# A change to a kernel

A Trainium2 kernel in raw Bass. Each change is traced through the code before it is run; then its result is given, and at the end why.

## The inputs

From the reference program:

~~~python
D_MODEL = 1024
BATCH = 1
SEQ = 512
DEPTH = 2
CONV_CH = D_MODEL // 2
CONV_WIDTH = 31
SGU_CH = D_MODEL // 2
SGU_GROUPS = 8
SGU_GROUP_CH = SGU_CH // SGU_GROUPS
SGU_CHUNK = 128
EVEN_IN = 2 * CONV_CH + 2 * SGU_CH
ATTN_GROUPS = ((128, 1), (512, 4), (2048, 16))
N_ATTN_GROUPS = len(ATTN_GROUPS)
HEADS_PER_GROUP = 8
HEAD_DIM = 128
ATTN_WIDTH = HEADS_PER_GROUP * HEAD_DIM
ODD_IN = N_ATTN_GROUPS * 3 * ATTN_WIDTH
ATTN_BLOCK = 128
ROT_DIM = HEAD_DIM // 4
ROPE_THETA = 500000.0
FFN_HIDDEN = ((-(-8 * D_MODEL // 3) + 255) // 256) * 256
N_EVEN = (DEPTH + 1) // 2
N_ODD = DEPTH // 2
DN_ALPHA = (2.0 * DEPTH) ** 0.25
DN_BETA = (8.0 * DEPTH) ** -0.25
LN_EPS = 1e-5
kernel_name = 'hybrid_conv_sgu_dilated_attn_deepnorm'
_drawn_inputs = setup_inputs
def setup_inputs(seed: int = 0) -> dict:
    key = jax.random.key(seed)
    ks = jax.random.split(key, 20)
    f32 = jnp.float32
    def nrm(k, shape, scale):
        return jax.random.normal(k, shape, f32) * scale
    x = jax.random.normal(ks[0], (BATCH, SEQ, D_MODEL), f32)
    positions = jnp.broadcast_to(jnp.arange(SEQ, dtype=jnp.int32), (BATCH, SEQ))
    ev_w_in = nrm(ks[1], (N_EVEN, D_MODEL, EVEN_IN), D_MODEL ** -0.5)
    ev_conv_w = nrm(ks[2], (N_EVEN, CONV_WIDTH, CONV_CH), CONV_WIDTH ** -0.5)
    ev_conv_b = nrm(ks[3], (N_EVEN, CONV_CH), 0.02)
    ev_conv_ln_g = 1.0 + nrm(ks[4], (N_EVEN, CONV_CH), 0.05)
    ev_conv_ln_b = nrm(ks[5], (N_EVEN, CONV_CH), 0.02)
    ev_sgu_ln_g = 1.0 + nrm(ks[6], (N_EVEN, SGU_CH), 0.05)
    ev_sgu_ln_b = nrm(ks[7], (N_EVEN, SGU_CH), 0.02)
    ev_w_spatial = nrm(ks[8], (N_EVEN, SGU_GROUPS, SGU_CHUNK, SGU_CHUNK), SGU_CHUNK ** -0.5)
    ev_b_spatial = 1.0 + nrm(ks[9], (N_EVEN, SGU_GROUPS, SGU_CHUNK), 0.1)
    ev_w_out = nrm(ks[10], (N_EVEN, CONV_CH + SGU_CH, D_MODEL), DN_BETA * (CONV_CH + SGU_CH) ** -0.5)
    od_w_qkv = nrm(ks[11], (N_ODD, D_MODEL, ODD_IN), D_MODEL ** -0.5)
    od_w_out = nrm(ks[12], (N_ODD, ATTN_WIDTH, D_MODEL), DN_BETA * ATTN_WIDTH ** -0.5)
    ffn_w_gate = nrm(ks[13], (DEPTH, D_MODEL, FFN_HIDDEN), D_MODEL ** -0.5)
    ffn_w_up = nrm(ks[14], (DEPTH, D_MODEL, FFN_HIDDEN), D_MODEL ** -0.5)
    ffn_w_down = nrm(ks[15], (DEPTH, FFN_HIDDEN, D_MODEL), DN_BETA * FFN_HIDDEN ** -0.5)
    ln_g = 1.0 + nrm(ks[16], (DEPTH, 2, D_MODEL), 0.05)
    ln_b = nrm(ks[17], (DEPTH, 2, D_MODEL), 0.02)
    return {'x': x, 'positions': positions,
            'ev_w_in': ev_w_in, 'ev_conv_w': ev_conv_w, 'ev_conv_b': ev_conv_b,
            'ev_conv_ln_g': ev_conv_ln_g, 'ev_conv_ln_b': ev_conv_ln_b,
            'ev_sgu_ln_g': ev_sgu_ln_g, 'ev_sgu_ln_b': ev_sgu_ln_b,
            'ev_w_spatial': ev_w_spatial, 'ev_b_spatial': ev_b_spatial, 'ev_w_out': ev_w_out,
            'od_w_qkv': od_w_qkv, 'od_w_out': od_w_out,
            'ffn_w_gate': ffn_w_gate, 'ffn_w_up': ffn_w_up, 'ffn_w_down': ffn_w_down,
            'ln_g': ln_g, 'ln_b': ln_b}
def setup_inputs(seed=0):
    import zlib
    import numpy as np
    out = dict(_drawn_inputs(seed))
    spreads = {}
    factors = {'ev_conv_b': 8.0,
     'ev_conv_ln_g': 6.241,
     'ev_conv_ln_b': 25.919,
     'ev_sgu_ln_g': 8.0,
     'ev_sgu_ln_b': 43.976,
     'ev_b_spatial': 3.469}
    for name, (base, spread) in spreads.items():
        noise = np.random.default_rng([zlib.crc32(name.encode()), seed]).standard_normal(out[name].shape)
        drawn = base * np.exp(spread * noise) if base else spread * noise
        out[name] = __import__('jax').numpy.asarray(drawn.astype(out[name].dtype))
    for name, factor in factors.items():
        out[name] = (out[name] * factor).astype(out[name].dtype)
    return out
~~~

## The kernel

This version passes the check below. Parts that the changes do not touch are left out, as marked.

~~~python
from contextlib import ExitStack
import numpy as np
import concourse.bass as bass
from concourse import mybir
F32 = mybir.dt.float32
F32R = mybir.dt.float32r
I32 = mybir.dt.int32
ACT = mybir.ActivationFunctionType
ALU = mybir.AluOpType
AXX = mybir.AxisListType.X
P = 128
D_MODEL = 1024
SEQ = 512
TILES = SEQ // P
# ... lines 15 to 23 left out
ROT = DH // 4
ROPE_THETA = 500000.0
NG = 3
DIL = 4
FFN = 2816
KF = FFN // P
# ... lines 30 to 32 left out
MASKED = -3.0e38
SHIFT_TILES = TILES - 1
SCALED_PARTS = 5
SLAB = 1024
RING = 4
N_IN, N_OUT, N_UP, N_DOWN, N_ATT = 16, 8, 2 * KF, KF, 72
# ... lines 39 to 41 left out
S_DOWN0 = S_UP0 + N_UP
S_ATT = S_DOWN0 + N_DOWN
# ... lines 44 to 50 stand in the diff
V_SLABS = NG * 4
TURN_SLABS = QK_SLABS + V_SLABS
BLOCKS_A = 2 * TILES - 1
BLOCKS = BLOCKS_A + 2 * TILES
PLAIN_TILES = 2
UNITS = KF - PLAIN_TILES
HALF = SEQ // 2
WARM_PRODUCTS = 10
KH = KD // 2
HT_FIRST = 3
HT_RING = 9
# ... lines 62 to 64 left out
MT = P // DIL
# ... lines 66 to 78 left out
    own = np.where(row >= col, 0.0, MASKED)
# ... lines 80 to 86 left out
    half = ROT // 2
# ... lines 88 to 91 left out
def trunk(nc, x, positions, ev_w_in, ev_conv_w, ev_conv_b, ev_conv_ln_g, ev_conv_ln_b, ev_sgu_ln_g,
# ... lines 93 to 95 left out
    with ctx:
        def sb(name, shape, dt=F32, scope=ctx):
            return scope.enter_context(nc.sbuf_tensor(name, shape, dt))
        def sem(name):
            return ctx.enter_context(nc.semaphore(name))
# ... lines 101 to 104 left out
        w_stage = [stage[:, j, :] for j in range(RING)]
        w_hi = [sb(f"w_hi{j}", [P, SLAB], F32R) for j in range(RING)]
        w_lo = [sb(f"w_lo{j}", [P, SLAB], F32R) for j in range(RING)]
# ... lines 108 to 123 left out
        pq = ctx.enter_context(nc.psum_tensor("pq", [P, 8, 512], F32))
# ... lines 125 to 140 left out
        with ExitStack() as s:
            ht = sb("ht", [P, KF, SEQ], F32, s)
            hr_hi = sb("hr_hi", [P, HT_FIRST, SEQ], F32R, s)
            hr_lo = sb("hr_lo", [P, HT_FIRST, SEQ], F32R, s)
            xs_hi = sb("xs_hi", [P, 3, KH, HALF], F32R, s)
            xs_lo = sb("xs_lo", [P, 3, KH, HALF], F32R, s)
            sums = sb("sums", [P, 3, SEQ], F32, s)
            gate = sb("gate", [P, 2, SEQ], F32, s)
# ... lines 149 to 152 left out
            def ht_rows(k):
                slot = k % HT_RING
                if slot < HT_FIRST:
                    return hr_hi[:, slot, :], hr_lo[:, slot, :]
# ... lines 157 to 162 stand in the diff
            pos_i = ones[:, :].bitcast(I32)
        with ExitStack() as s:
# ... lines 165 to 180 left out
            m_den = sb("m_den", [P, QUAD, TILES], F32, s)
# ... lines 182 to 187 stand in the diff
        w_loaded = [sem(f"w_loaded{j}") for j in range(RING)]
        w_hi_ready = sem("w_hi_ready")
        w_lo_ready = sem("w_lo_ready")
        w_used = sem("w_used")
# ... lines 192 to 234 left out
        acc_done = sem("acc_done")
# ... lines 236 to 261 left out
        s12_lo_set = sem("s12_lo_set")
        s3_lo_set = sem("s3_lo_set")
        d_lo_set = sem("d_lo_set")
        a1_used = sem("a1_used")
        s12_used = sem("s12_used")
        s3_used = sem("s3_used")
        p3_done = sem("p3_done")
        d_used = sem("d_used")
# ... lines 270 to 277 left out
        gate_set = sem("gate_set")
# ... lines 279 to 284 stand in the diff
        near_done = sem("near_done")
# ... lines 286 to 321 left out
        def plain(slab):
            return slab - sum(min(max(slab - up - RING, 0), N_UP - RING) for up in (S_UP0, S_UP1))
# ... lines 324 to 369 left out
        def head_rows(head):
            t_hi, t_lo = (ot_hi, ot_lo) if head < QUAD else (xt_hi, xt_lo)
# ... lines 372 to 374 left out
        class Link:
            def __init__(self, eng, which):
                self.eng, self.sem, self.n = eng, which, 0
            def mark(self, ins):
                ins.then_inc(self.sem, 1)
                self.n = self.n + 1
# ... lines 381 to 386 stand in the diff
            def cols(w, c):
# ... lines 388 to 390 left out
            def rows(w, k):
                return chunks(w)[:, k:k + 1, :]
# ... lines 393 to 404 left out
            if S_ATT <= slab < S_OUT1:
                turn, n = divmod(slab - S_ATT, TURN_SLABS)
                if n < QK_SLABS:
                    return cols(od_w_qkv[0], (n // 2 % NG * 3 + n % 2) * HEADS + turn * QUAD + n // (2 * NG))
                g, a = divmod(n - QK_SLABS, 4)
                return square(od_w_qkv[0], 2 * a, (g * 3 + 2) * HEADS * DH + turn * QUAD * DH)
            if S_DOWN0 <= slab < S_ATT:
# ... lines 412 to 419 stand in the diff
            def load_view(slab, turns, view):
                slot = slab % RING
                behind_units = [(up // S_UP1, slab - up - N_UP) for up in (S_UP0, S_UP1)
                                if up + N_UP <= slab < up + N_UP + RING]
                if behind_units:
                    layer, j = behind_units[0]
# ... lines 426 to 432 stand in the diff
            def load_ln(e, layer, which):
                if e:
                    sp.wait_ge(x_normed, 2 * SHIFT_TILES * e)
                    sp.wait_ge(x_normed_end, 2 * e)
                if e == 2:
                    sp.wait_ge(qk_set, HEADS * NG)
# ... lines 439 to 441 left out
            sp.dma_start(ident[:, :], ident_in).then_inc(ident_loaded, 16)
            for i in range(TILES):
                sp.dma_start(x_res[:, i, :], x[0, i * P:(i + 1) * P, :]).then_inc(x_loaded[i], 16)
# ... lines 445 to 465 left out
            def load_up(first, layer):
# ... lines 467 to 471 left out
                with sp.Fori(2, N_UP // RING) as t:
                    for j in range(RING):
                        slot = (first + j) % RING
# ... lines 475 to 498 stand in the diff
            for half in range(2):
                cols = slice(half * 512, (half + 1) * 512)
                sp.wait_ge(x_normed_end, 2 * 3 + half + 1)
                sp.dma_start(out[0, SHIFT_TILES * P:SEQ, cols], x_res[:, SHIFT_TILES, cols]).then_inc(out_stored, 16)
            sp.wait_ge(out_stored, 16 * (TILES + 1))
        @block.gpsimd
        def _(pool):
# ... lines 506 to 508 left out
            def split_low(slab, turns=0):
                pool.wait_ge(w_hi_ready, plain(slab) + 1 + RING * turns)
                pool.tensor_tensor(w_lo[slab % RING][:, :], w_stage[slab % RING][:, :],
                                   w_hi[slab % RING][:, :].bitcast(F32), ALU.subtract).then_inc(w_lo_ready, 1)
# ... lines 513 to 517 left out
            def norm(e, following):
                if e < 3:
                    split_low(following)
                add_shift(e, 0)
                add_shift(e, 1)
                if e < 3:
                    split_low(following + 1)
                add_shift(e, 2)
                if e < 3:
                    split_low(following + 2)
                    if e in (0, 2):
                        keep_x(e, following)
                    else:
                        split_low(following + 3)
# ... lines 532 to 559 left out
            def feed_forward(down, e):
                with pool.Fori(0, N_DOWN // RING) as t:
                    for j in range(RING):
                        split_low(down + j, t)
# ... lines 564 to 577 stand in the diff
                pe.wait_ge(w_lo_ready, plain(slab) + 1 + RING * turns)
            def columns(slab, bank, tiles=(0, TILES)):
                hi, lo = (w[slab % RING][:, :].rearrange("p (k n) -> p k n", n=P) for w in (w_hi, w_lo))
# ... lines 581 to 591 left out
            def columns_behind_norm(first, banks, e):
                pe.wait_ge(xt_set, 2 * TILES * (e + 1) + 4)
                for j, bank in enumerate(banks):
                    slab_ready(first + j)
                    columns(first + j, bank, (0, 2))
                    if j == 1:
                        turn_x(e + 1, 2)
                        turn_x(e + 1, 3)
# ... lines 600 to 611 stand in the diff
                    if e and i < SHIFT_TILES:
                        pe.wait_ge(x_normed, 2 * ((e - 1) * SHIFT_TILES + i) + half + 1)
                    elif e:
# ... lines 615 to 746 left out
            def finish_tiles(e, slab, rows):
                for j in range(3):
                    slab_ready(slab + j)
                for i in range(TILES):
                    for j, (t_hi, t_lo) in enumerate(rows):
                        last = both_halves(slab + j, t_hi, t_lo, i, False, j == 2)
                        if i == TILES - 1:
                            last.then_inc(w_used, 1)
                            if j < 2 and e < 3:
                                turn_x(e + 1, j)
                    if i < TILES - 1:
                        last.then_inc(acc_done, 1)
            for k in range(CC):
                pe.wait_ge(mixlo_set, CC + k + 1)
# ... lines 761 to 766 stand in the diff
                b11 = [t[:, 0:KH, lo_half] for t in (xt_hi, xt_lo)]
# ... lines 768 to 771 left out
                def block_product(bank, slot, half, x_block, first):
                    if slot is None:
                        hi, lo = (half_chunks(t[:, 0, 2 * half:2 * half + 2, :].rearrange("p k n -> p (k n)"))
                                  for t in (xs_hi, xs_lo))
                    else:
                        hi, lo = (half_chunks(w[(up + slot) % RING][:, half * 512:(half + 1) * 512]) for w in (w_hi, w_lo))
                    o = bank[:, lo_half]
                    for k in range(KH):
                        pe.matmul(o, hi[:, k, :], x_block[0][:, k, :], start=(first and k == 0), stop=False,
                                  skip_group_check=True)
# ... lines 782 to 830 left out
                columns(up + 3, 5).then_inc(w_used, 1)
# ... lines 832 to 843 left out
                difference(last, last % 2)
# ... lines 845 to 850 stand in the diff
                        pe.wait_ge(hid_set, done + KF - 1)
                        whole_rows(down, *ht_rows(0), first=True, banks_read=(hid_set, done + KF))
                    else:
                        whole_rows(down + k, *ht_rows(k))
                pe.wait_ge(ht_set, done + KF)
# ... lines 856 to 998 left out
        def _(act):
            def split_high(slab, turns=0):
                act.wait_ge(w_loaded[slab % RING], 16 * (slab // RING + 1) + 16 * turns)
                behind_units = [(up // S_UP1, slab - up - N_UP) for up in (S_UP0, S_UP1)
                                if up + N_UP <= slab < up + N_UP + RING]
                if behind_units:
                    layer, j = behind_units[0]
# ... lines 1006 to 1018 stand in the diff
                    if e == 1:
                        squares, values_in = ht[:, 2 * i:2 * i + 2, :], tile_banks(i)
# ... lines 1021 to 1043 left out
                def split(j):
                    if e < 3:
                        split_high(following + j)
# ... lines 1047 to 1060 stand in the diff
                root(2)
                split(1)
# ... lines 1063 to 1157 left out
            def feed_forward(layer, up, down, e):
# ... lines 1159 to 1204 left out
                def keep_q2(u, par):
                    act.wait_ge(q2_done, base + u + 1)
                    act.wait_ge(hid_set, done + u + 1)
                    act.activation(gate[:, par, 0:HALF], unit_banks(par)[1][:, 0:HALF], ACT.Copy).then_inc(q2_kept_set, 1)
                def keep_z(u, par, static=None):
# ... lines 1210 to 1212 left out
                    act.activation(z_kept[:, :], unit_banks(par)[2][:, 0:HALF], ACT.Copy).then_inc(z_kept_set, 1)
                def unit_gate(u, par):
                    act.wait_ge(c12_set, base + u + 1)
                    act.activation(gate[:, par, :], gate[:, par, :], ACT.Silu).then_inc(gate_set, 1)
                def high_ht(k):
                    act.wait_ge(hid_set, done + k + 1)
                    if k >= HT_RING:
                        act.wait_ge(w_used, plain(down + k - HT_RING) + 1)
# ... lines 1221 to 1226 stand in the diff
                    keep_q2(u + 1, 1 - par)
                    if static is None or static < UNITS - 2:
# ... lines 1229 to 1231 left out
                    if static == UNITS - 2:
# ... lines 1233 to 1239 stand in the diff
                high_a1(0, 0, 0)
                high_x(2, xs_hi[:, 1, :, :], x_v, -1.0)
# ... lines 1242 to 1246 left out
                act.wait_ge(w_used, plain(up) + RING)
# ... lines 1248 to 1253 left out
                with act.Fori(0, (UNITS - 4) // 2) as t:
                    for j in range(2):
                        unit_step(2 * t + 1 + j, 1 - j)
# ... lines 1257 to 1262 stand in the diff
                high_ht(2)
                unit_gate(last, last % 2)
                split_high(down + 3)
# ... lines 1266 to 1396 left out
        def _(dve):
            link = Link(dve, dve_link)
            def x_low(e, i):
                for half in range(2):
                    n = 2 * TILES * e + 2 * i + half + 1
                    dve.wait_ge(xt_hi_set, n)
# ... lines 1403 to 1410 stand in the diff
                summed = halves(x_res[:, i, :]) if final_tile(e, i) else banks
                link.mark(dve.scalar_tensor_tensor(out=summed, in0=halves(x_res[:, i, :]), scalar=ALPHA, in1=banks,
                                                   op0=ALU.mult, op1=ALU.subtract if e % 2 else ALU.add,
# ... lines 1414 to 1417 left out
            def norm_gain(e, i):
# ... lines 1419 to 1429 left out
                dve.scalar_tensor_tensor(out=banks, in0=banks, scalar=neg_mean[:, i:i + 1], in1=halves(norm_g[:, :]),
                                         op0=ALU.add, op1=ALU.mult).then_inc(x_gained, 1)
# ... lines 1432 to 1434 left out
            def norm_end(e, i):
# ... lines 1436 to 1439 left out
                for half in range(2):
# ... lines 1441 to 1456 stand in the diff
                norm_gain(e, 2)
                norm_scale(e, 2)
                norm_in(e, 3)
                norm_gain(e, 3)
                norm_end(e, 3)
                low(2)
                low(3)
# ... lines 1464 to 1621 left out
            def feed_forward(layer, up, e):
# ... lines 1623 to 1700 left out
                def corner_22(u, par):
# ... lines 1702 to 1704 left out
                    dve.tensor_tensor(bank_u[:, HALF:SEQ], bank_u[:, 0:HALF], z_kept[:, :], ALU.add).then_inc(c22_set, 1)
                def corner_12(u, par):
                    dve.wait_ge(p3_done, base + u + 1)
                    dve.tensor_tensor(gate[:, par, HALF:SEQ], u_kept[:, par, :], unit_banks(par)[2][:, 0:HALF], ALU.add
                                      ).then_inc(c12_set, 1)
                def unit_hidden(u, par):
                    dve.wait_ge(gate_set, done + PLAIN_TILES + u + 1)
                    dve.wait_ge(c22_set, base + u + 1)
                    dve.wait_ge(d_used, base + u + 1)
                    dve.tensor_tensor(ht[:, bass.ds(u + PLAIN_TILES, 1), :].rearrange("p a n -> p (a n)"),
                                      unit_banks(par)[0], gate[:, par, :], ALU.mult).then_inc(hid_set, 1)
                def low_ht(k):
# ... lines 1717 to 1722 stand in the diff
                    low_s12(u + 1)
# ... lines 1724 to 1729 left out
                    if more:
                        sum31(u + 2, par, None if static is None else static + 2)
# ... lines 1732 to 1738 stand in the diff
                    unit_hidden(u, par)
# ... lines 1740 to 1757 left out
                with dve.Fori(0, (UNITS - 4) // 2) as t:
                    for j in range(2):
                        unit_step(2 * t + 1 + j, 1 - j)
# ... lines 1761 to 1766 stand in the diff
                for k in range(2, KF):
                    low_ht(k)
                    if layer == 0 and k in (8, 9, 10, 11):
# ... lines 1770 to 1925 left out
~~~

## The check

Each version is built for the chip and then run in the instruction-level simulator with its race detector on. The run must end, and the outputs must be finite and agree with the reference within bounds. A version can fail by a data race, a semaphore race, a deadlock, NaN or inf, wrong values, a read of memory that it has not written, or a refusal by the build. The simulator fills memory that was never written with NaN and refuses most reads of bytes that still belong to an earlier tile. The race detector takes semaphore waits and drains, with what follows from them, as order. Queue order serves between TensorE's matmuls and transposes, except in the row-tile case below; on another engine it does not order a compute instruction's write after an earlier compute instruction's read, whatever the distance. It also counts as data races, when nothing orders them, two engines on one PSUM bank and 32-partition quadrant, reads included; two matmuls from different row tiles of one tiling mode into one bank and quadrant; and two Pool instructions in which different Q7 cores both read or both write the same 16 partitions, the cores being counted from each operand's start partition. A wait on an engine's compute instruction covers its earlier compute instructions. Most reads of SBUF or PSUM bytes last written under another tensor's name are refused, padding included.

## Change 1, to the kernel above

~~~diff
--- before.py
+++ after.py
@@ -44,7 +44,14 @@
 S_OUT1 = S_ATT + N_ATT
 S_UP1 = S_OUT1 + N_OUT
 S_DOWN1 = S_UP1 + N_UP
-N_SLABS = S_DOWN1 + N_DOWN
+PAIRS = KF // 2
+FRONT_ROWS = 2
+SUM4_SLABS = (PAIRS + 1) // 2
+S_REST = S_DOWN1 + 2 * PAIRS
+S_SUM4 = S_REST + FRONT_ROWS
+S_ROWS = S_SUM4 + SUM4_SLABS
+N_SLABS = S_ROWS + PAIRS - FRONT_ROWS
+OP_SLOTS = 4
 QUAD = 4
 TURNS = HEADS // QUAD
 QK_SLABS = QUAD * NG * 2
@@ -157,6 +164,19 @@
                 n, half = divmod(slot - HT_FIRST, 2)
                 chunks = slice(2 * half, 2 * half + 2)
                 return tuple(t[:, n, chunks, :].rearrange("p k n -> p (k n)") for t in (xs_hi, xs_lo))
+            def pair_blocks(j):
+                return ht[:, 2 * j:2 * j + 2, :].rearrange("p a (b n) -> p (a b) n", n=HALF)
+            def pair_sums(j):
+                return sums[:, :, :].rearrange("p a n -> p (a n)").rearrange("p (s b n) -> p s b n", s=2, n=HALF)[:, j % 2, :, :]
+            def op_slot(slot):
+                if slot == 0:
+                    return tuple(t[:, 0:2, :].rearrange("p a n -> p (a n)") for t in (hr_hi, hr_lo))
+                return tuple(t[:, (1, 0, 2)[slot - 1], :, :].rearrange("p k n -> p (k n)") for t in (xs_hi, xs_lo))
+            def op_pair(j):
+                return op_slot(j % OP_SLOTS)
+            def op_row(m):
+                half = slice((m % 2) * 512, (m % 2) * 512 + 512)
+                return tuple(t[:, half] for t in op_slot((PAIRS - OP_SLOTS + m // 2) % OP_SLOTS))
             x_r1, x_v, x_t4, x_t3 = (ht_room(10 + 2 * n, 2) for n in range(4))
             x_kept = ht_room(18, 4)
             rot_tmp = gate[:, 0, :].rearrange("p (n t) -> p n t", n=4)
@@ -182,6 +202,7 @@
             m_fac = sb("m_fac", [P, QUAD, TILES], F32, s)
             fac_tok = sb("fac_tok", [P, TILES, QUAD], F32, s)
             fac_far = sb("fac_far", [P, DIL, QUAD], F32, s)
+            t_rows = nc.dram_tensor("t_rows", (2 * PAIRS + SUM4_SLABS, P, SLAB), F32, kind="Internal").ap()
             v_rows = nc.dram_tensor("v_rows", (TURNS, SEQ, QUAD * DH), F32, kind="Internal").ap()
             far_rows = nc.dram_tensor("far_rows", (TURNS, SEQ * 2 * QUAD), F32, kind="Internal").ap()
             fac_rows = nc.dram_tensor("fac_rows", (TURNS, SEQ * QUAD), F32, kind="Internal").ap()
@@ -279,6 +300,16 @@
         hid_set = sem("hid_set")
         hthi_set = sem("hthi_set")
         ht_set = sem("ht_set")
+        t_copied = sem("t_copied")
+        t_two = sem("t_two")
+        t_three = sem("t_three")
+        t_four = sem("t_four")
+        h_sum_set = sem("h_sum_set")
+        op_hi_set = sem("op_hi_set")
+        op_lo_set = sem("op_lo_set")
+        m_done = sem("m_done")
+        m_kept_set = sem("m_kept_set")
+        corner_set = sem("corner_set")
         qk_copied = sem("qk_copied")
         qk_set = sem("qk_set")
         rot_read = sem("rot_read")
@@ -381,6 +412,15 @@
                 return self.n
             def wait(self, value=None):
                 self.eng.wait_ge(self.sem, self.n if value is None else value)
+        def row_blocks(slab):
+            if S_SUM4 <= slab < S_ROWS:
+                q = slab - S_SUM4
+                return ht[:, 4 * q + 1:min(4 * q + 4, KF):2, 0:HALF]
+            return pair_blocks(row_pair(slab))[:, 0:4:3, :]
+        def slab_width(slab):
+            return SLAB // 2 if slab == S_ROWS - 1 else SLAB
+        def row_pair(slab):
+            return slab - S_REST if slab < S_SUM4 else slab - S_ROWS + FRONT_ROWS
         def slab_view(slab):
             def chunks(w):
                 return w.rearrange("(k p) n -> p k n", p=P)
@@ -412,8 +452,12 @@
                 return rows(ffn_w_down[0], slab - S_DOWN0)
             if S_OUT1 <= slab < S_UP1:
                 return rows(od_w_out[0], slab - S_OUT1)
-            if slab >= S_DOWN1:
-                return rows(ffn_w_down[1], slab - S_DOWN1)
+            if S_DOWN1 <= slab < S_REST:
+                return t_rows[slab - S_DOWN1].unsqueeze(1)
+            if S_SUM4 <= slab < S_ROWS:
+                return t_rows[2 * PAIRS + slab - S_SUM4][:, 0:slab_width(slab)].unsqueeze(1)
+            if slab >= S_REST:
+                return rows(ffn_w_down[1], 2 * row_pair(slab) + 1)
             raise ValueError("this slab is addressed in its loop")
         @block.sync
         def _(sp):
@@ -426,7 +470,7 @@
                     sp.wait_ge(d_lo_set if j % 2 else s4_set, layer * UNITS + UNITS - 1 + j // 2)
                 elif slab >= RING:
                     sp.wait_ge(w_lo_ready, plain(slab - RING) + 1 + RING * turns)
-                dst = w_stage[slot][:, :].rearrange("p (k n) -> p k n", k=view.shape[1])
+                dst = w_stage[slot][:, 0:slab_width(slab)].rearrange("p (k n) -> p k n", k=view.shape[1])
                 sp.dma_start(dst, view).then_inc(w_loaded[slot], 16)
             def load(slab):
                 load_view(slab, 0, slab_view(slab))
@@ -475,24 +519,26 @@
                         sp.wait_ge(d_lo_set if j % 2 else s4_set, base + 2 * t - 3 + j // 2)
                         sp.dma_start(w_stage[slot].rearrange("p (k n) -> p k n", n=P),
                                      gate_up[j % 2][:, :, 2 * t + j // 2, :]).then_inc(w_loaded[slot], 16)
-            def load_down(first, layer, e):
+            def load_down(first, layer, e, end):
+                if layer:
+                    sp.wait_ge(t_four, 16 * PAIRS)
                 load(first)
                 load(first + 1)
                 load_ln(e, layer, 1)
-                for slab in range(first + 2, first + N_DOWN):
+                for slab in range(first + 2, end):
                     load(slab)
             load_up(S_UP0, 0)
             for q in range(TILES):
                 sp.dma_start(pos_i[q * ROT:(q + 1) * ROT], positions[:, q * P:(q + 1) * P].partition_broadcast(ROT)
                              ).then_inc(rot_loaded, 16)
-            load_down(S_DOWN0, 0, 1)
+            load_down(S_DOWN0, 0, 1, S_ATT)
             for slab in range(S_ATT, S_OUT1):
                 load(slab)
             load_ln(2, 1, 0)
             for slab in range(S_OUT1, S_UP1):
                 load(slab)
             load_up(S_UP1, 1)
-            load_down(S_DOWN1, 1, 3)
+            load_down(S_DOWN1, 1, 3, N_SLABS)
             for i in range(SHIFT_TILES):
                 sp.wait_ge(x_normed, 2 * (3 * SHIFT_TILES + i + 1))
                 sp.dma_start(out[0, i * P:(i + 1) * P, :], x_res[:, i, :]).then_inc(out_stored, 16)
@@ -564,14 +610,41 @@
                 for slab in range(down + N_DOWN // RING * RING, down + N_DOWN):
                     split_low(slab)
                 norm(e, down + N_DOWN)
+            def block_sums(j, step):
+                left, right = slice(0, 512), slice(512, SLAB)
+                upper, lower = (ffn_w_down[1][(2 * j + n) * P:(2 * j + n + 1) * P, :] for n in range(2))
+                both, own = t_rows[2 * j], t_rows[2 * j + 1]
+                four = t_rows[2 * PAIRS + j // 2][:, (j % 2) * 512:(j % 2) * 512 + 512]
+                if step == 0:
+                    pool.dma_start(own, upper).then_inc(t_copied, 16)
+                elif step == 1:
+                    pool.dma_start(both.rearrange("p (a n) -> p a n", a=2),
+                                   lower[:, right].unsqueeze(1).broadcast_to([P, 2, 512])).then_inc(t_copied, 16)
+                    pool.dma_start(four, lower[:, left]).then_inc(t_copied, 16)
+                elif step == 2:
+                    pool.wait_ge(t_copied, 48 * (j + 1))
+                    pool.dma_start(both.rearrange("p (a n) -> p a n", a=2),
+                                   upper[:, right].unsqueeze(1).broadcast_to([P, 2, 512]), accum_op=ALU.add
+                                   ).then_inc(t_two, 16)
+                elif step == 3:
+                    pool.dma_start(own[:, right], upper[:, left], accum_op=ALU.add).then_inc(t_two, 16)
+                elif step == 4:
+                    pool.wait_ge(t_two, 32 * (j + 1))
+                    pool.dma_start(both[:, left], upper[:, left], accum_op=ALU.add).then_inc(t_three, 16)
+                else:
+                    pool.wait_ge(t_three, 16 * (j + 1))
+                    pool.dma_start(four, both[:, left], accum_op=ALU.add).then_inc(t_four, 16)
             feed_forward(S_DOWN0, 1)
-            with pool.Fori(0, N_ATT // RING - 1) as t:
-                for j in range(RING):
-                    split_low(S_ATT + RING + j, t)
+            for n, slab in enumerate(range(S_ATT + RING, S_OUT1)):
+                split_low(slab)
+                if n < 6 * PAIRS:
+                    block_sums(*divmod(n, 6))
             for slab in range(S_OUT1, S_UP1):
                 split_low(slab)
             norm(2, S_UP1)
-            feed_forward(S_DOWN1, 3)
+            for slab in range(S_DOWN1, S_DOWN1 + RING):
+                split_low(slab)
+            norm(3, N_SLABS)
         @block.tensor
         def _(pe):
             def slab_ready(slab, turns=0):
@@ -600,12 +673,12 @@
                 pe.wait_ge(xt_set, 2 * TILES * (e + 2))
                 for j, bank in enumerate(banks):
                     columns(first + j, bank, (2, TILES)).then_inc(w_used, 1)
-            def tokens(slab, base, width, bank, t_hi, t_lo, tile, first, end):
+            def tokens(slab, base, width, bank, t_hi, t_lo, tile, first, end, resumed=False):
                 hi, lo = (w[slab % RING][:, base:base + width] for w in (w_hi, w_lo))
                 o = bank[:, 0:width]
-                pe.matmul(o, t_hi[:, tile * P:(tile + 1) * P], hi, start=first, stop=False)
-                pe.matmul(o, t_hi[:, tile * P:(tile + 1) * P], lo, start=False, stop=False)
-                return pe.matmul(o, t_lo[:, tile * P:(tile + 1) * P], hi, start=False, stop=end)
+                pe.matmul(o, t_hi[:, tile * P:(tile + 1) * P], hi, start=first, stop=False, skip_group_check=resumed)
+                pe.matmul(o, t_hi[:, tile * P:(tile + 1) * P], lo, start=False, stop=False, skip_group_check=resumed)
+                return pe.matmul(o, t_lo[:, tile * P:(tile + 1) * P], hi, start=False, stop=end, skip_group_check=resumed)
             def turn_x(e, i):
                 for half in range(2):
                     bank = turn_bank(e, i, half)
@@ -761,6 +834,78 @@
                 if k == 0:
                     whole_rows(S_OUT0 + 4, mix_hi[:, 0, :], mix_lo[:, 0, :])
             finish_tiles(0, S_OUT0 + 5, [(mix_hi[:, row, :], mix_lo[:, row, :]) for row in (1, 2, 3)])
+            def down_by_blocks(down, done):
+                def product(slab, side, t_hi, t_lo, part, tile, right, first=False, end=False, resumed=False):
+                    cols = slice(part * HALF, (part + 1) * HALF)
+                    for r in range(2):
+                        last = tokens(slab, 512 * side, 512, pq[:, 2 * (tile + r) + right, :], t_hi[:, cols], t_lo[:, cols],
+                                      r, first, end, resumed)
+                    return last
+                for j in range(PAIRS):
+                    both, own = down + 2 * j, down + 2 * j + 1
+                    op, first, end = op_pair(j), j == 0, j == PAIRS - 1
+                    def by_three(): return product(both, 0, *op, 2, 0, 1, first, end)
+                    def by_two(): return product(both, 1, *op, 0, 0, 0, first, end)
+                    def by_own(): return product(own, 0, *op, 3, 2, 0, first, end)
+                    def by_own_two(): return product(own, 1, *op, 1, 2, 1, first, end)
+                    slab_ready(both)
+                    pe.wait_ge(op_lo_set, 2 * j + 1)
+                    if not end:
+                        by_three()
+                        by_two().then_inc(w_used, 1)
+                        slab_ready(own)
+                        pe.wait_ge(op_lo_set, 2 * j + 2)
+                        if first:
+                            pe.wait_ge(hid_set, done + KF)
+                        by_own()
+                        by_own_two().then_inc(w_used, 1)
+                        continue
+                    slab_ready(own)
+                    pe.wait_ge(op_lo_set, 2 * j + 2)
+                    by_own()
+                    by_three().then_inc(m_done, 1)
+                    by_own_two().then_inc(m_done, 1)
+                    by_two().then_inc(w_used, 2)
+                def rows_ready(slab):
+                    slab_ready(slab)
+                    pe.wait_ge(op_lo_set, 2 * PAIRS + slab - S_REST + 1)
+                def plain_rows(slab):
+                    rows_ready(slab)
+                    if slab == S_REST:
+                        pe.wait_ge(corner_set, 1)
+                    op = op_row(slab - S_REST)
+                    product(slab, 0, *op, 1, 2, 0, resumed=True)
+                    if slab == S_REST:
+                        pe.wait_ge(corner_set, 2)
+                    product(slab, 1, *op, 0, 2, 1, resumed=True).then_inc(w_used, 1)
+                for slab in range(S_REST, S_SUM4):
+                    plain_rows(slab)
+                pe.wait_ge(corner_set, 4)
+                for slab in range(S_SUM4, S_ROWS):
+                    rows_ready(slab)
+                    t_hi, t_lo = op_row(slab - S_REST)
+                    if slab < S_ROWS - 1:
+                        product(slab, 0, t_hi, t_lo, 0, 0, 0, resumed=True)
+                        product(slab, 1, t_hi, t_lo, 1, 0, 0, resumed=True).then_inc(w_used, 1)
+                        continue
+                    for r in range(2):
+                        last = tokens(slab, 0, 512, pq[:, 2 * r, :], t_hi, t_lo, r, False, True, True)
+                        last.then_inc(w_used if r else acc_done, 1)
+                for slab in range(S_ROWS, N_SLABS - 3):
+                    plain_rows(slab)
+                for slab in range(N_SLABS - 3, N_SLABS):
+                    rows_ready(slab)
+                for r in range(2):
+                    for slab in range(N_SLABS - 3, N_SLABS):
+                        t_hi, t_lo = op_row(slab - S_REST)
+                        for side in range(2):
+                            part = slice((1 - side) * HALF, (2 - side) * HALF)
+                            last = tokens(slab, 512 * side, 512, pq[:, 2 * (2 + r) + side, :], t_hi[:, part], t_lo[:, part],
+                                          r, False, slab == N_SLABS - 1, True)
+                        if r:
+                            last.then_inc(w_used, 1)
+                    if r == 0:
+                        last.then_inc(acc_done, 1)
             def feed_forward(layer, up, down, e):
                 done, base = layer * KF, layer * UNITS
                 lo_half, hi_half = slice(0, HALF), slice(HALF, SEQ)
@@ -845,6 +990,10 @@
                 remainder_21(last - 1, 1 - last % 2)
                 remainder_12(last, last % 2, None)
                 remainder_21(last, last % 2, None)
+                if layer:
+                    pe.wait_ge(hid_set, done + KF - 1)
+                    down_by_blocks(down, done)
+                    return
                 for k in range(KF - 3):
                     pe.wait_ge(ht_set, done + k + 1)
                     if k == 0:
@@ -1006,13 +1155,15 @@
                     act.wait_ge((a1_used, s12_used, s3_used, d_used)[j], (layer + 1) * UNITS - (j == 3))
                 elif slab >= RING:
                     act.wait_ge(w_used, plain(slab - RING) + 1 + RING * turns)
-                act.activation(w_hi[slab % RING][:, :], w_stage[slab % RING][:, :], ACT.Copy).then_inc(w_hi_ready, 1)
+                width = slab_width(slab)
+                act.activation(w_hi[slab % RING][:, 0:width], w_stage[slab % RING][:, 0:width], ACT.Copy
+                               ).then_inc(w_hi_ready, 1)
             def x_high(e, i):
                 for half in range(2):
                     act.wait_ge(xt_turned, 2 * TILES * e + 2 * i + half + 1)
                     act.activation(x_columns(e, xt_hi, half, i), x_turned(e, turn_bank(e, i, half)[:, :]), ACT.Copy
                                    ).then_inc(xt_hi_set, 1)
-            def norm(e, following):
+            def norm(e, following, between=None):
                 def squares_of(i):
                     n = e * TILES + i
                     act.wait_ge(row_summed, n + 1)
@@ -1047,14 +1198,20 @@
                 split(0)
                 squares_of(0)
                 root(0)
+                if between:
+                    between(0)
                 scale(0)
                 squares_of(1)
                 root(1)
+                if between:
+                    between(1)
                 if e == 3:
                     act.wait_ge(x_scaled, SCALED_PARTS * e + 2)
                     act.wait_ge(ln_loaded[e], 32)
                     act.activation(tile_banks(0), halves(norm_g[:, :]), ACT.Copy).then_inc(gain_copied, 1)
                 scale(1)
+                if between:
+                    between(2)
                 high(0)
                 squares_of(2)
                 high(1)
@@ -1221,6 +1378,30 @@
                     elif k >= HT_FIRST:
                         act.wait_ge(d_used, base + UNITS)
                     act.activation(ht_rows(k)[0], ht[:, k, :], ACT.Copy).then_inc(hthi_set, 1)
+                def high_sums(j):
+                    act.wait_ge(h_sum_set, 3 * j + 2)
+                    if j >= OP_SLOTS:
+                        act.wait_ge(w_used, plain(down + 2 * (j - OP_SLOTS) + 1) + 1)
+                    elif j == 1:
+                        act.wait_ge(s12_used, base + UNITS)
+                    elif j:
+                        act.wait_ge(d_used, base + UNITS)
+                    act.activation(op_pair(j)[0][:, 0:3 * HALF].rearrange("p (b n) -> p b n", n=HALF), pair_sums(j), ACT.Copy
+                                   ).then_inc(op_hi_set, 1)
+                def high_own(j):
+                    act.wait_ge(hid_set, done + 2 * j + 1)
+                    act.activation(op_pair(j)[0][:, 3 * HALF:4 * HALF], pair_blocks(j)[:, 1, :], ACT.Copy
+                                   ).then_inc(op_hi_set, 1)
+                def high_row(slab):
+                    split_high(slab)
+                    m = slab - S_REST
+                    if m < 2 * OP_SLOTS:
+                        act.wait_ge(w_used, plain(down + 2 * (PAIRS - OP_SLOTS + m // 2) + 1) + 1)
+                    else:
+                        act.wait_ge(w_used, plain(slab - 2 * OP_SLOTS) + 1)
+                    src = row_blocks(slab)
+                    act.activation(op_row(m)[0][:, 0:src.shape[1] * HALF].rearrange("p (b n) -> p b n", n=HALF), src, ACT.Copy
+                                   ).then_inc(op_hi_set, 1)
                 def unit_step(u, par, static=None):
                     high_d(u, par, static)
                     high_s12(u + 1)
@@ -1233,7 +1414,8 @@
                         high_d(u + 1, 1 - par, static + 1)
                     keep_u(u + 1, 1 - par)
                     if static == UNITS - 2:
-                        high_ht(0)
+                        if not layer:
+                            high_ht(0)
                         split_high(down)
                     unit_gate(u, par)
                 high_x(1, xs_hi[:, 0, :, :], x_r1)
@@ -1257,6 +1439,32 @@
                 for u in range(UNITS - 3, UNITS - 1):
                     unit_step(u, u % 2, u)
                 last = UNITS - 1
+                if layer:
+                    high_sums(0)
+                    split_high(down + 1)
+                    high_own(0)
+                    unit_gate(last, last % 2)
+                    split_high(down + 2)
+                    split_high(down + 3)
+                    high_sums(1)
+                    high_own(1)
+                    for j in range(2, PAIRS):
+                        split_high(down + 2 * j)
+                        split_high(down + 2 * j + 1)
+                        high_sums(j)
+                        high_own(j)
+                    for slab in range(S_REST, S_SUM4):
+                        high_row(slab)
+                    for n, (dst, bank) in enumerate(((sums[:, 0:2, :], 1), (gate[:, :, :], 5))):
+                        act.wait_ge(m_done, n + 1)
+                        act.activation(dst, pq[:, bank:bank + 3:2, :], ACT.Copy).then_inc(m_kept_set, 1)
+                    for slab in range(S_SUM4, S_ROWS + 3):
+                        high_row(slab)
+                    def between(n):
+                        for slab in ((S_ROWS + 3,), (S_ROWS + 4,), range(S_ROWS + 5, N_SLABS))[n]:
+                            high_row(slab)
+                    norm(e, N_SLABS, between)
+                    return
                 high_ht(1)
                 split_high(down + 1)
                 split_high(down + 2)
@@ -1403,8 +1611,10 @@
                     dve.tensor_tensor(x_columns(e, xt_lo, half, i), x_turned(e, turn_bank(e, i, half)[:, :]),
                                       x_columns(e, xt_hi, half, i).bitcast(F32), ALU.subtract).then_inc(xt_set, 1)
             def norm_in(e, i):
-                if i < TILES - 1:
-                    dve.wait_ge(acc_done, e * (TILES - 1) + i + 1)
+                if e == 3 and i == 1:
+                    dve.wait_ge(w_used, plain(S_ROWS))
+                elif i < TILES - 1:
+                    dve.wait_ge(acc_done, e * (TILES - 1) + i + (e < 3 or i == 0))
                 else:
                     dve.wait_ge(w_used, plain((S_UP0, S_ATT, S_UP1, N_SLABS)[e]))
                 banks = tile_banks(i)
@@ -1441,16 +1651,22 @@
                     cols = slice(half * 512, (half + 1) * 512)
                     dve.scalar_tensor_tensor(out=x_res[:, i, cols], in0=tile_banks(1 if e == 3 else i)[:, half, :], scalar=rstd[:, i:i + 1],
                                              in1=norm_b[:, cols], op0=ALU.mult, op1=ALU.add).then_inc(x_normed_end, 1)
-            def norm(e):
+            def norm(e, between=None):
                 def low(i):
                     if e < 3:
                         x_low(e + 1, i)
                 norm_in(e, 0)
+                if between:
+                    between(0)
                 norm_gain(e, 0)
                 norm_scale(e, 0)
                 norm_in(e, 1)
+                if between:
+                    between(1)
                 norm_gain(e, 1)
                 norm_scale(e, 1)
+                if between:
+                    between(2)
                 norm_in(e, 2)
                 low(0)
                 low(1)
@@ -1717,6 +1933,94 @@
                     dve.wait_ge(hthi_set, done + k + 1)
                     hi, lo = ht_rows(k)
                     dve.tensor_tensor(lo, ht[:, k, :], hi.bitcast(F32), ALU.subtract).then_inc(ht_set, 1)
+                def low_slab(slab):
+                    width = slab_width(slab)
+                    dve.wait_ge(w_hi_ready, plain(slab) + 1)
+                    dve.wait_ge(w_lo_ready, plain(slab))
+                    dve.tensor_tensor(w_lo[slab % RING][:, 0:width], w_stage[slab % RING][:, 0:width],
+                                      w_hi[slab % RING][:, 0:width].bitcast(F32), ALU.subtract).then_inc(w_lo_ready, 1)
+                def sums_of(j):
+                    blocks, room = pair_blocks(j), pair_sums(j)
+                    dve.wait_ge(hid_set, done + 2 * j + 2)
+                    if j < 2:
+                        dve.wait_ge(s3_lo_set, base + UNITS)
+                        dve.wait_ge(s12_lo_set, base + UNITS)
+                    else:
+                        dve.wait_ge(op_lo_set, 2 * (j - 2) + 1)
+                    dve.tensor_tensor(room[:, 0:2, :], blocks[:, 1:3, :], blocks[:, 0:1, :].broadcast_to([P, 2, HALF]),
+                                      ALU.subtract).then_inc(h_sum_set, 1)
+                    dve.wait_ge(h_sum_set, 3 * j + 1)
+                    dve.tensor_tensor(room[:, 2, :], room[:, 1, :], blocks[:, 1, :], ALU.add).then_inc(h_sum_set, 1)
+                def fourth_sum(j):
+                    blocks, room = pair_blocks(j), pair_sums(j)
+                    dve.wait_ge(h_sum_set, 3 * j + 2)
+                    dve.tensor_tensor(blocks[:, 0, :], blocks[:, 3, :], room[:, 2, :], ALU.subtract).then_inc(h_sum_set, 1)
+                def low_sums(j):
+                    hi, lo = (t[:, 0:3 * HALF].rearrange("p (b n) -> p b n", n=HALF) for t in op_pair(j))
+                    dve.wait_ge(op_hi_set, 2 * j + 1)
+                    dve.tensor_tensor(lo, pair_sums(j), hi.bitcast(F32), ALU.subtract).then_inc(op_lo_set, 1)
+                def low_own(j):
+                    hi, lo = (t[:, 3 * HALF:4 * HALF] for t in op_pair(j))
+                    dve.wait_ge(op_hi_set, 2 * j + 2)
+                    dve.tensor_tensor(lo, pair_blocks(j)[:, 1, :], hi.bitcast(F32), ALU.subtract).then_inc(op_lo_set, 1)
+                def low_row(slab):
+                    low_slab(slab)
+                    m = slab - S_REST
+                    src = row_blocks(slab)
+                    hi, lo = (t[:, 0:src.shape[1] * HALF].rearrange("p (b n) -> p b n", n=HALF) for t in op_row(m))
+                    if slab < S_SUM4 or slab >= S_ROWS:
+                        dve.wait_ge(h_sum_set, 3 * (row_pair(slab) + 1))
+                    dve.wait_ge(op_hi_set, 2 * PAIRS + m + 1)
+                    dve.tensor_tensor(lo, src, hi.bitcast(F32), ALU.subtract).then_inc(op_lo_set, 1)
+                def corners(n):
+                    left, right = ((pq[:, 4 * b + side:4 * b + side + 3:2, :] for b in (1, 0)) for side in range(2))
+                    (c11, c21), (c12, c22) = left, right
+                    both = sums[:, 0:2, :]
+                    if n == 0:
+                        dve.wait_ge(m_kept_set, 1)
+                        dve.tensor_tensor(both, c11, both, ALU.subtract).then_inc(corner_set, 1)
+                    elif n == 1:
+                        dve.wait_ge(corner_set, 1)
+                        dve.wait_ge(m_kept_set, 2)
+                        dve.scalar_tensor_tensor(out=c12, in0=both, scalar=-1.0, in1=c12, op0=ALU.mult, op1=ALU.subtract
+                                                 ).then_inc(corner_set, 1)
+                    elif n == 2:
+                        dve.wait_ge(w_used, plain(S_REST))
+                        dve.wait_ge(corner_set, 1)
+                        dve.tensor_tensor(c21, c21, both, ALU.add).then_inc(corner_set, 1)
+                    else:
+                        dve.wait_ge(corner_set, 3)
+                        dve.scalar_tensor_tensor(out=c22, in0=c21, scalar=-1.0, in1=gate[:, :, :], op0=ALU.mult,
+                                                 op1=ALU.subtract).then_inc(corner_set, 1)
+                def down_by_blocks():
+                    sums_of(1)
+                    low_own(0)
+                    corner_12(last, last % 2)
+                    unit_hidden(last, last % 2)
+                    fourth_sum(0)
+                    low_sums(1)
+                    low_own(1)
+                    fourth_sum(1)
+                    sums_of(2)
+                    for j in range(2, PAIRS):
+                        low_slab(S_DOWN1 + 2 * j)
+                        fourth_sum(j)
+                        if j < PAIRS - 1:
+                            sums_of(j + 1)
+                        low_slab(S_DOWN1 + 2 * j + 1)
+                        low_sums(j)
+                        low_own(j)
+                    for slab in range(S_REST, S_SUM4):
+                        low_row(slab)
+                    for n in range(4):
+                        corners(n)
+                    for slab in range(S_SUM4, S_ROWS + 3):
+                        low_row(slab)
+                    def between(n):
+                        for slab in ((S_ROWS + 3,), (S_ROWS + 4,), range(S_ROWS + 5, N_SLABS))[n]:
+                            low_row(slab)
+                    dve.wait_ge(corner_set, 4)
+                    norm(3, between)
                 def unit_step(u, par, static=None):
                     sum4(u + 1, 1 - par)
                     low_d(u, par)
@@ -1732,7 +2036,8 @@
                         sum2(u + 2, par)
                     else:
                         low_d(u + 1, 1 - par, static + 1)
-                        low_ht(0)
+                        if not layer:
+                            low_ht(0)
                     corner_12(u, par)
                     if not more:
                         corner_22(u + 1, 1 - par)
@@ -1761,6 +2066,11 @@
                 for u in range(UNITS - 3, UNITS - 1):
                     unit_step(u, u % 2, u)
                 last = UNITS - 1
+                if layer:
+                    sums_of(0)
+                    low_sums(0)
+                    down_by_blocks()
+                    return
                 low_ht(1)
                 corner_12(last, last % 2)
                 unit_hidden(last, last % 2)
~~~

### Trace

1. Hunks in order.
   - Constants: PAIRS, SUM4_SLABS, S_REST, S_SUM4, S_ROWS, new N_SLABS.
   - Helpers over `ht`, `sums`, `hr_*`, `xs_*`: `pair_blocks`, `pair_sums`, `op_slot`, `op_row`.
   - DRAM scratch `t_rows`, and ten semaphores.
   - `row_blocks`, `slab_width`, `slab_view`: new slab sources. `load_view` gets a width, `load_down` an end and a `t_four` wait.
   - Pool: the attention loop is unrolled with `block_sums`; only four splits remain for S_DOWN1.
   - PE: `tokens` gets `resumed`; `down_by_blocks` is added and layer 1 uses it.
   - ACT: `split_high` width, `norm` with `between`, `high_sums`, `high_own`, `high_row`, and two copies of PSUM into `sums` and `gate`.
   - DVE: `norm_in` waits, `low_slab`, `sums_of`, `fourth_sum`, `low_row`, `corners`, `down_by_blocks`.

2. Numbers. KF = 22, so PAIRS = 11 and SUM4_SLABS = 6. S_REST = S_DOWN1+22, S_SUM4 = S_DOWN1+24, S_ROWS = S_DOWN1+30, N_SLABS = S_ROWS+9. The last sum slab is S_ROWS-1, with 512 columns. Its pair is j = 10, whose `four` is `t_rows[27]`, left half only, so the unwritten right half is never loaded.

3. Scratch DMAs. Are the accumulates ordered? For j = 0, `own`, `both` and `four` raise `t_copied` to 48; step 2 waits for 48 before it accumulates. Step 4 waits for `t_two` 32 (both adds), step 5 for `t_three` 16. Each wait names the full total of everything issued on that semaphore, so the partial-count hazard that the Trainium skill describes on its DMA page (two DMAs in flight sharing one semaphore) does not apply. At j = 10 the totals are 528, 352, 176, 176. There are 68 split trips against 66 steps, so all are issued. SP waits `t_four` for 16*11. Closed.

4. `w_lo_ready` has two writers. Pool does S_DOWN1 to S_DOWN1+3. DVE starts at j = 2, slab S_DOWN1+4, and `low_slab` first waits `w_lo_ready, plain(slab)`, which includes every Pool increment. From then on DVE alone increments. The increments are in one order.

5. `w_used`. Pairs 0 to 9 give two each; pair 10 gives 2 at once through `by_two().then_inc(w_used, 2)`. Each of the next 17 slabs gives one, except that S_ROWS-1 has `acc_done` on r = 0 and `w_used` on r = 1. The total matches plain(N_SLABS).

6. Algebra, with A11, A21, A12, A22 as blocks 0, 1, 2, 3 of `pair_blocks`. The room holds A21-A11, A12-A11, A12-A11+A21; block 0 becomes A22-A12+A11-A21. `by_three` goes to banks 1 and 3, `by_two` to 0 and 2, `by_own` = A21·B11 to 4 and 6, `by_own_two` to 5 and 7. For C22 (banks 5, 7) the scheme needs M3 - A21·B11 - (A12-A11)(B11+B12), plus the later block-0 row product with B22; that expands to A21·B12 + A22·B22. It therefore requires `c11` in `corners(0)` to be banks 4 and 6, `c12` 5 and 7, `c21` 0 and 2, `c22` 1 and 3.

7. Does `corners` produce those banks? The line is `left, right = ((pq[:, 4 * b + side:4 * b + side + 3:2, :] for b in (1, 0)) for side in range(2))`. Both levels are generator expressions. Unpacking into `left, right` runs the outer one to its end, and yields two inner generators whose bodies have not been evaluated. Their `side` is the outer generator's variable, held by closure, and it is 1 after the unpacking. Only then does `(c11, c21), (c12, c22) = left, right` run the bodies. With side = 1: left gives b = 1 → 5:8:2, banks 5 and 7; b = 0 → 1:4:2, banks 1 and 3. Right gives the same. So c11 = c12 = banks 5, 7 and c21 = c22 = banks 1, 3. Banks 4, 6 and 0, 2 are never touched here.

8. Consequence for order. `corners(0)` waits `m_kept_set, 1`, then reads c11, now banks 5 and 7. ACT's first copy needs only `m_done` 1, set by `by_three`. On PE the last pair runs `by_own()`, `by_three().then_inc(m_done, 1)`, `by_own_two().then_inc(m_done, 1)`. With banks 4 and 6 the read would be covered, since `by_own` precedes `by_three`. Banks 5 and 7 are written by `by_own_two`, after `m_done` 1.

9. Does any earlier DVE wait cover pair 10? `low_row(S_REST)` and `low_row(S_REST+1)` wait on ACT's `high_row`, whose `w_used` waits are for slabs S_REST-4 and S_REST-3 (pair 9) and pair 7. `op_lo_set` is DVE's own. None needs pair 10's products. So the DVE read of banks 5, 7 and the PE writes there are unordered.

10. A second conflict sits in the same place. ACT's second copy reads `pq[:, 5:8:2, :]` after `m_done` 2, while `corners(0)` on DVE is released by `m_kept_set` 1. Two engines are on banks 5 and 7 without order; the Trainium skill's PSUM page counts read against read in one bank and quadrant as a collision.

11. Values are wrong as well. `both` becomes M_own_two - M3 instead of A21·B11 - M3, and C11 in banks 0 and 2 never gets its correction. The result would be finite and far off.

12. Remaining places. `corners(1)` has one PSUM input with `both` in SBUF, and `corners(3)` has one PSUM input with `gate`; both are legal. The ACT write of `sums` after `m_done` 1 follows PE's wait on `op_lo_set`, hence `low_sums(10)`; DVE's `fourth_sum(10)` is earlier in that queue and covered. `row_blocks` for q = 5 gives only k = 21, one block, matching the 512-column slab. `norm_in(3, 1)` waits plain(S_ROWS), after all sum slabs. Nothing here fails earlier; lines left out of `norm` cannot be checked.

13. Weighing. The late-bound `side` makes `corners(0)` read banks that PE is still writing and that ACT reads too, with no wait between. This is met before the outputs are compared, so the forecast is a data race on PSUM banks 5 and 7, with wrong values behind it.

Verdict before the run: it fails with a data race (chance of passing: 4 in 100).

### Result

The version deadlocked.

~~~text
DeadlockException: Deadlock detected!
simulate(): machine quiescent with 17 timeline(s) still parked — deadlock:
  core 0 I-1021: parked on SemWait { wait: SyncWait { sync_type: semaphore, id: 104, ant_name: Some("w_hi_ready"), wait_mode: sem_ge_imm, wait_value: Some(137), wait_reg: None }, receive_overhead_ns: 35 }
  core 0 I-10346: parked on SemWait { wait: SyncWait { sync_type: semaphore, id: 207, ant_name: Some("h_sum_set"), wait_mode: sem_ge_imm, wait_value: Some(4), wait_reg: None }, receive_overhead_ns: 7 }
[cut]
~~~

## Trying a fix

The cut message shows `h_sum_set` waiting for 4, a number of I-10346, and `w_hi_ready` waiting for 137, of I-1021. `sums_of(0)` gives two increments. `down_by_blocks` on DVE then calls `sums_of(1)`; its first subtraction gives the third, and `dve.wait_ge(h_sum_set, 3 * j + 1)` wants 4. The missing one belongs to `fourth_sum(0)`, which change 1 placed later in the same queue. `corner_12(last, ...)` stands behind it too, so ACT stops in `unit_gate` before `split_high(down + 2)`; likely that is Pool's 137. A repair must put three increments of pair 0 before pair 1; moving `fourth_sum(0)` first keeps every `3 * j` count true, while a lower wait would misalign `high_sums(1)`. The late-bound `side` of steps 7 to 11 is a second, hidden fault; an inner list binds it at once.

~~~diff
--- before.py
+++ after.py
@@ -1974,5 +1974,5 @@
                     dve.tensor_tensor(lo, src, hi.bitcast(F32), ALU.subtract).then_inc(op_lo_set, 1)
                 def corners(n):
-                    left, right = ((pq[:, 4 * b + side:4 * b + side + 3:2, :] for b in (1, 0)) for side in range(2))
+                    left, right = ([pq[:, 4 * b + side:4 * b + side + 3:2, :] for b in (1, 0)] for side in range(2))
                     (c11, c21), (c12, c22) = left, right
                     both = sums[:, 0:2, :]
@@ -1994,9 +1994,9 @@
                                                  op1=ALU.subtract).then_inc(corner_set, 1)
                 def down_by_blocks():
+                    fourth_sum(0)
                     sums_of(1)
                     low_own(0)
                     corner_12(last, last % 2)
                     unit_hidden(last, last % 2)
-                    fourth_sum(0)
                     low_sums(1)
                     low_own(1)
~~~

`h_sum_set` now reaches 2, 3, 4, 5, so `sums_of(1)`, `high_sums(1)` and `fourth_sum(1)` find their counts, and later pairs follow the same pattern. Block 0 of pair 0 is overwritten only after the wait for 2, which covers its reader. `corners` then uses banks 4, 6, 5, 7, 0, 2, 1 and 3 as the algebra needs. The remaining risk is an ordering or count in the left-out lines of `norm` and `feed_forward`, hidden until now by the deadlock. Chance of passing: 82 in 100.

The patched version passed the check.

The pass confirms that the patched order clears the deadlock. The inner-list hunk was not tested alone, and the version was not run on a chip. It cures, and gives up `sums_of(1)`, `low_own(0)`, `corner_12(last, ...)` and `unit_hidden(last, ...)` ahead of `fourth_sum(0)`. "A repair must put three increments" is false: a separate semaphore for `fourth_sum` would do. "A lower wait would misalign `high_sums(1)`" is false: for pair 1 a wait of 3 leaves its 5 covering `sums_of(1)`.

## Why change 1 failed

The deciding rule comes from the code: the wait for `3 * j + 1` counts all three increments of each earlier pair, so as many as it names must be issued before it; on one in-order stream a wait can never be met by an increment issued behind it. Nothing protected this before the change, which brought in both the semaphore and the call order. The Trainium skill's hang page names unsatisfiable semaphore waits as a cause of hangs, so a chip would hang too (not run).

The second fault follows Python's rule that a generator body reads an enclosing variable when it is run.

The trace in hindsight. Step 12 went wrong with "Nothing here fails earlier". No step counted `h_sum_set`, although step 1 lists both `sums_of` and `fourth_sum`, and steps 3 to 5 counted other semaphores. It was taken for granted that three increments per pair arrive in pair order. Running pairs 0 and 1 by hand in the printed call order would have shown otherwise. Pairs from 2 on have `fourth_sum(j - 1)` before `sums_of(j)`, so only pair 1 fails.

Steps 7 to 11 read the code correctly, but the race and the wrong values were never reached, so no run shows them. Step 13 ranked them as met first, wrongly: `corners(0)` comes only after the loop over all pairs. The patched version lacks this fault too, since its inner lists are built while `side` still has its own value.

To carry over. When one semaphore counts several stages of each item and the stages are software-pipelined, list the increments in issue order for the first two items and compare each wait with that count, above all a wait on the engine that also does the incrementing.
